# A change to a kernel

A Trainium2 kernel in Tile. Each change is traced through the code before it is run; then its result is given, and at the end why.

## The inputs

From the reference program:

~~~python
D_MODEL = 1024
BATCH = 1
SEQ = 256
DEPTH = 1
PLE_DIM = 256
EPS = 1e-6
SSD_HEADS = 16
SSD_HEAD_DIM = 64
SSD_INNER = SSD_HEADS * SSD_HEAD_DIM
SSD_GROUPS = 2
SSD_STATE = 64
SSD_CONV = 4
SSD_CHUNK = 128
SSD_CONV_CH = SSD_INNER + 2 * SSD_GROUPS * SSD_STATE
ATT_HEADS = 16
ATT_HEAD_DIM = 64
ATT_INNER = ATT_HEADS * ATT_HEAD_DIM
MOBA_BLOCK = 256
MOBA_TOPK = 3
MOBA_QCHUNK = 16
ROPE_THETA = 10000.0
IN_SPLITS = (SSD_INNER, SSD_CONV_CH, SSD_HEADS, ATT_INNER, ATT_INNER, ATT_INNER, D_MODEL, D_MODEL)
IN_WIDTH = 7440
N_GROUPS = 4
EXPERTS_PER_GROUP = 8
TOPK_IN_GROUP = 2
D_EXPERT = 256
kernel_name = "hybrid_ssd_moba_hiermoe_block"
~~~

The reference program's inputs, by name, type and shape:

~~~text
x: float32 [1, 256, 1024]
p: float32 [1, 1, 256, 256]
positions: int32 [1, 256]
attn_norm_w: float32 [1, 1024]
w_in: float32 [1, 1024, 7440]
conv_w: float32 [1, 4, 1280]
conv_b: float32 [1, 1280]
dt_bias: float32 [1, 16]
a_log: float32 [1, 16]
d_skip: float32 [1, 16]
ssd_norm_w: float32 [1, 1024]
w_ssd_out: float32 [1, 1024, 1024]
w_attn_out: float32 [1, 1024, 1024]
w_out: float32 [1, 1024, 1024]
moe_norm_w: float32 [1, 1024]
w_router_group: float32 [1, 1024, 4]
b_router_group: float32 [1, 4]
w_router_expert: float32 [1, 1024, 32]
b_router_expert: float32 [1, 32]
w_exp_gate: float32 [1, 4, 8, 1024, 256]
w_exp_up: float32 [1, 4, 8, 1024, 256]
w_exp_down: float32 [1, 4, 8, 256, 1024]
ple_norm_w: float32 [1, 1024]
w_ple: float32 [1, 256, 1024]
w_ple_gate: float32 [1, 1024, 1024]
final_norm_w: float32 [1024]
~~~

## The kernel

This version passes the check below. Parts that the changes do not touch are left out, as marked.

~~~python
from collections import deque
import numpy as np
import concourse.bass as bass
import concourse.tile as tile
from concourse import mybir
from concourse.bass import ds
F32 = mybir.dt.float32
F32R = mybir.dt.float32r
BF16 = mybir.dt.bfloat16
I32 = mybir.dt.int32
U32 = mybir.dt.uint32
AF = mybir.ActivationFunctionType
OP = mybir.AluOpType
AX = mybir.AxisListType
ET = mybir.EngineType
PSUM = bass.MemoryType.PSUM
DRAM = bass.MemoryType.DRAM
P = 128
D = 1024
S = 256
NT = S // P
NK = D // P
NE = 32
CAP = 32
PREFETCH = {100: 4, 108: 1, 130: 4, 140: 2, 150: 2, 158: 1, 168: 1, 170: 1, 171: 5}
SPLIT_AHEAD = 2
SPLIT_UNTIL = 32
LOAD_AHEAD = 4
LOAD_UNTIL = 26
NPRE = 25
FIRST = 1
SCORES_FIRST = 200
NT1 = ((6, 0), (7, 0))
OUT_ACT = 384
GU_ORDER = {(7, 1): ((0, 1, 2), (3,))}
EARLY_SPLITS = 5
SPLIT_FIRST = 260
PLE_AT = 72
EMBED_AT = 6
MAXOV = 16
EPS = 1e-6
NPAGE = 26
NQUART = 4
BIG = -1.0e30
MAGIC = 12582912.0
IN_CHUNKS = (
# ... lines 47 to 52 left out
def columns(widths):
    at, o = {}, 0
    for n, w in widths:
        at[n] = (o, w)
        o += w
    return at, o
CST, CSTW = columns((("slot1", 32), ("io32", 32), ("gid", 32), ("io16", 16), ("eid", 1), ("r32", 8)))
PAR, PARW = columns((("mnw", 8), ("pnw", 8), ("br", 36), ("even", 8)))
EARLY, EARLYW = columns((("triu", 128), ("zero", 128), ("cmask", 128), ("ones", 128), ("invf", 32),
                         ("cw", 40), ("cb", 10), ("snw", 8), ("dskip", 8), ("alog", 16), ("dtb", 16)))
CSAW = EARLY["cw"][0]
# ... lines 64 to 67 left out
    parts = []
    e = -2
    for _ in range(6):
# ... lines 71 to 76 left out
def split_row_blocks(w, cols):
    out = []
    for c0, cw in cols:
        for h in range(2):
            out.append(w[h * 512:(h + 1) * 512, c0:c0 + cw].reshape(4, P, cw).transpose(1, 0, 2).reshape(-1))
    return np.concatenate(out)
def rows_apart(w):
    e, r, c = w.shape
    return np.ascontiguousarray(w.reshape(e, r // P, P, c).transpose(0, 2, 1, 3)).reshape(e, r, c)
def feature_cols(v):
    return v.reshape(-1, P).T
def halves_apart(w):
    e, r, c = w.shape
    return np.ascontiguousarray(w.reshape(e, 2, P, 2, c // 2).transpose(0, 2, 3, 1, 4)).reshape(e, 2 * r, c // 2)
# ... lines 91 to 95 left out
    def put(n, v):
        m, d = (CST, c) if n in CST else (EARLY, ca)
        d[:, m[n][0]:m[n][0] + m[n][1]] = v
# ... lines 99 to 148 left out
def build(tc, nc, A, out):
    from contextlib import ExitStack
    with ExitStack() as ctx:
        ctx.enter_context(tc.manual_schedule(engines={ET.SP}))
        emit(ctx, tc, nc, A, out)
def emit(ctx, tc, nc, A, out):
    V, SC, PE, G, SP = nc.vector, nc.scalar, nc.tensor, nc.gpsimd, nc.sync
    kp = ctx.enter_context(tc.tile_pool(name="keep", bufs=1))
    sm = ctx.enter_context(tc.tile_pool(name="small", bufs=2))
    pgp = ctx.enter_context(tc.tile_pool(name="pages", bufs=NPAGE))
    qp = ctx.enter_context(tc.tile_pool(name="quarter", bufs=NQUART))
    psp = ctx.enter_context(tc.tile_pool(name="psum", bufs=1, space=PSUM))
    drp = ctx.enter_context(tc.tile_pool(name="dram", bufs=1, space=DRAM))
    def pg(shape, name, dt=F32):
        return pgp.tile([P] + shape, dt, tag="pg", name=name)
    def qt(shape, name, dt=F32):
        return qp.tile([P] + shape, dt, tag="qt", name=name)
    def acc(name, n=2):
        return [psp.tile([P, 512], F32, tag="acc", name=f"{name}_{i}", bufs=4) for i in range(n)]
    def ps1(shape, name, parts=P, dt=F32):
        return psp.tile([parts] + shape, dt, tag="s", name=name, bufs=2)
    def ps2(shape, name, parts=P, dt=F32):
        return psp.tile([parts] + shape, dt, tag="pt", name=name, bufs=1)
    def ps3(shape, name, parts=P):
        return psp.tile([parts] + shape, F32, tag="o", name=name, bufs=1)
    mm = lambda o, l, r, start, stop: PE.matmul(o, l, r, start=start, stop=stop, skip_group_check=True)
    def mmh(o, l, r, start, stop):
        with tc.high_priority(offset=FIRST):
            mm(o, l, r, start, stop)
    def late(f):
        return lambda *a, **k: tc.keep_in_program_order(f(*a, **k))
    cst = kp.tile([P, CSTW], F32, name="cst")
    par = kp.tile([P, PARW], F32, name="par")
    C = lambda n: cst[:, CST[n][0]:CST[n][0] + CST[n][1]]
    R = lambda n: par[:, PAR[n][0]:PAR[n][0] + PAR[n][1]]
    x_sb = pg([NT, D], "x_sb")
    early = pg([2048], "early")
    E_ = lambda n: early[:, EARLY[n][0]:EARLY[n][0] + EARLY[n][1]]
    eo = [EARLYW]
    def et(shape, parts=P):
        n = int(np.prod(shape))
        a = early[0:parts, eo[0]:eo[0] + n]
        eo[0] += n
        assert eo[0] <= 2048
        if len(shape) == 1:
            return a
        names = "abcd"[:len(shape)]
        return a.rearrange(f"p ({' '.join(names)}) -> p {' '.join(names)}", **dict(zip(names, shape)))
    xn = pg([NT, D], "xn")
    ident = kp.tile([P, P], F32, name="ident")
# ... lines 199 to 203 left out
    def spread(row, ones, name):
        for c, o in enumerate(acc(name)):
            mm(o, ones, row[0:1, 512 * c:512 * c + 512], True, True)
            SC.copy(row[:, 512 * c:512 * c + 512], o)
# ... lines 208 to 221 left out
    def w_load(b):
        n, h, src, off, cw = blocks[b]
        t = pg([4, cw], f"wr{b}")
        raws[b] = t
        tf = t.rearrange("p k c -> p (k c)")
        for o, n in ((0, 2 * cw), (2 * cw, 2 * cw)) if b == 0 else ((0, 4 * cw),):
            SP.dma_start(tf[:, o:o + n], bass.AP(tensor=A[src].tensor, offset=A[src].offset + off + o,
                                                 ap=[[4 * cw, P], [1, n]]))
    def split(hi, lo, raw, pieces, scales=None):
        n = raw.shape[1]
        if scales is not None:
            for i in range(n):
                sc = scales[:, i:i + 1]
                SC.activation(hi[:, i], raw[:, i], AF.Copy, scale=sc)
                V.scalar_tensor_tensor(lo[:, i], raw[:, i], sc, hi[:, i].bitcast(F32), op0=OP.mult, op1=OP.subtract)
            return
        st = n // pieces
        for i in range(pieces):
            split_rows(hi, lo, raw, slice(i * st, (i + 1) * st))
    def split_rows(hi, lo, raw, s):
        SC.copy(hi[:, s], raw[:, s])
        V.tensor_tensor(lo[:, s], raw[:, s], hi[:, s].bitcast(F32), op=OP.subtract)
    def w_split(b):
        cw = blocks[b][4]
        his[b], los[b] = pg([4, cw], f"wh{b}", F32R), pg([4, cw], f"wl{b}", F32R)
        with tc.high_priority(offset=SPLIT_FIRST if b > 2 else 1):
            split(his[b], los[b], raws.pop(b), 2)
# ... lines 249 to 251 left out
    pos_i = kp.tile([P, NT], I32, name="pos_i")
    rank_c = kp.tile([P, 2 * P], BF16, name="rank_c")
# ... lines 254 to 256 left out
    mhalf = kp.tile([P, 4], F32, name="mhalf")
    G.memset(xn[0:1, 1, 0:P], 1.0)
    G.memset(mhalf, -0.5)
    def rms_inv(ss, n, scale, eps, name, E=V):
        v = sm.tile([P, n], F32, name="v" + name, tag="rv")
        r = sm.tile([P, n], F32, name="r" + name, tag="rr")
        E.tensor_scalar(v, ss, scale, eps, op0=OP.mult, op1=OP.add)
        G.tensor_tensor(r, v, mhalf[:, 0:n], op=OP.pow)
        return r
    hT_hi, hT_lo = pg([NK, S], "hT_hi", F32R), pg([NK, S], "hT_lo", F32R)
    inv1 = {}
    def norm_factor(t):
        if t == 0:
            ss = sm.tile([P, 2], F32, name="ss0")
# ... lines 271 to 273 left out
            tot = sm.tile([P, 1], F32, name="tot0")
            V.tensor_tensor(tot, ss[:, 0:1], ss[:, 1:2], op=OP.add)
        else:
# ... lines 277 to 279 left out
            tot = sm.tile([P, 1], F32, name="tot1")
            SC.activation(pg([D], "sq1"), x_sb[:, t, :], AF.Square, accum_out=tot)
        inv1[t] = rms_inv(tot, 1, 1.0 / D, EPS, f"a{t}")
    def norm_scale(t):
        for j in range(2):
            s = slice(512 * j, 512 * j + 512)
            if t:
                SC.activation(xn[:, t, s], xn[:, t, s], AF.Copy, scale=inv1[t])
            else:
                V.scalar_tensor_tensor(xn[:, t, s], x_sb[:, t, s], inv1[t], anb[:, s], op0=OP.mult, op1=OP.mult)
    def norm_transpose(t, j, between=lambda: None):
        ts_ = slice(t * P, (t + 1) * P)
        pt = ps1([4, P], f"hTp{t}{j}")
        for k4 in range(4):
            k = 4 * j + k4
            PE.transpose(pt[:, k4, :], xn[:, t, k * P:(k + 1) * P], ident)
        between()
        ks = slice(4 * j, 4 * j + 4)
        SC.copy(hT_hi[:, ks, ts_], pt)
        V.tensor_tensor(hT_lo[:, ks, ts_], pt, hT_hi[:, ks, ts_].bitcast(F32), op=OP.subtract)
    start = tc.manual_schedule(engines={ET.PE, ET.Activation, ET.DVE})
    start.__enter__()
    def row_splits(b):
        his[b], los[b] = (pg([4, blocks[b][4]], f"w{i}{b}", F32R) for i in "hl")
        rows = iter(range(4))
        def some_rows():
            i = next(rows)
            split_rows(his[b], los[b], raws[b], slice(i, i + 1))
            if i == 3:
                raws.pop(b)
        return some_rows
# ... lines 311 to 320 left out
    CW = lambda tap, f: cwh[:, tap * 10 + f:tap * 10 + f + 1]
    CB = lambda f: cwh[:, 40 + f:41 + f]
    trig = {}
    def emit_trig():
        W = NT * 32
        work = pg([2048], "trig")
# ... lines 327 to 331 left out
        posf = sm.tile([P, NT], F32, name="posf", tag="posf")
# ... lines 333 to 340 left out
        V.tensor_scalar(rd, pr, MAGIC, MAGIC, op0=OP.add, op1=OP.subtract)
        V.tensor_tensor(pr, pr, rd, op=OP.subtract)
# ... lines 343 to 345 left out
        V.tensor_scalar(r2, q, MAGIC, MAGIC, op0=OP.add, op1=OP.subtract)
        V.tensor_tensor(q, q, r2, op=OP.subtract)
# ... lines 348 to 355 left out
    T = {}
# ... lines 357 to 398 left out
    def ensure(b, ahead=None):
        if ahead is None:
            ahead = SPLIT_AHEAD if b < SPLIT_UNTIL else 1
        while splitted[0] <= min(b + ahead, len(blocks) - 1):
            while loaded[0] <= min(splitted[0] + (LOAD_AHEAD if b < LOAD_UNTIL else 1), len(blocks) - 1):
                w_load(loaded[0])
                loaded[0] += 1
            w_split(splitted[0])
            splitted[0] += 1
    def conv_silu(ps, raw, u, f0, nf, name):
        for i in range(nf // 2):
            SC.copy(raw[:, 2 * i:2 * i + 2], ps[i])
        for f in range(nf):
            SC.activation(u[:, f, :], ps[f // 2][:, f % 2, :], AF.Identity, scale=CW(3, f0 + f), bias=CB(f0 + f))
        for f in range(nf):
            for d in (1, 2, 3):
                V.scalar_tensor_tensor(u[:, f, d:S], raw[:, f, 0:S - d], CW(3 - d, f0 + f), u[:, f, d:S],
                                       op0=OP.mult, op1=OP.add)
        SC.activation(raw, u, AF.Tanh)
        V.scalar_tensor_tensor(u, raw, 1.0, u, op0=OP.add, op1=OP.mult)
    def ev_bc():
        ssd_s = pg([4, 512], "ssd_s")
        T["ssd_s"] = ssd_s
        raw = ssd_s[:, 0].rearrange("p (f s) -> p f s", f=2)
        T["bc"] = ssd_s[:, 1].rearrange("p (f s) -> p f s", f=2)
        conv_silu(T.pop("ps_bc"), raw, T["bc"], 8, 2, "bc")
    def ev_x(c):
        if c == 0:
            T["xraw"] = pg([NK, S], "xraw")
            T["xs"] = pg([NK, S], "xsT")
        s = slice(4 * c, 4 * c + 4)
        conv_silu(T.pop(f"ps_x{c}"), T["xraw"][:, s], T["xs"][:, s], 4 * c, 4, f"x{c}")
        if c == 1:
            T.pop("xraw")
# ... lines 433 to 450 left out
    def ev_z(c):
        ps = T.pop(f"ps_z{c}")
        if c == 0:
            T["gz"] = pg([NK, S], "gz")
        for i in range(2):
            g = T["gz"][:, 4 * c + 2 * i:4 * c + 2 * i + 2]
            SC.activation(g, ps[i], AF.Tanh, scale=0.5)
            V.scalar_tensor_tensor(g, g, 1.0, ps[i], op0=OP.add, op1=OP.mult)
    def ev_g(n, c):
        ps = T.pop(f"ps_{n}{c}")
        if c == 0:
            T["t" + n] = pg([NK, S], "t" + n)
        for i in range(2):
            SC.activation(T["t" + n][:, 4 * c + 2 * i:4 * c + 2 * i + 2], ps[i], AF.Tanh, scale=0.5)
# ... lines 465 to 470 left out
        SC.activation(u, ab, AF.Exp, scale=-1.0)
        V.tensor_scalar(d, u, 2.0, None, op0=OP.add)
        V.reciprocal(d, d)
        V.tensor_tensor(s, u, d, op=OP.mult)
        V.tensor_tensor(z, s, s, op=OP.mult)
# ... lines 476 to 478 left out
        V.scalar_tensor_tensor(q, q, 2.0, s, op0=OP.add, op1=OP.mult)
# ... lines 480 to 486 left out
    def ssd():
# ... lines 488 to 505 left out
        scr = drp.tile([16, NT, P], F32, name="scr")
        SP.dma_start(scr, acT)
        LT = []
# ... lines 509 to 538 left out
        XC = pg([NT, D], "XC")
# ... lines 540 to 561 left out
        for _ in range(4):
# ... lines 563 to 583 left out
    def ssd_norm():
# ... lines 585 to 595 left out
        sc_ = sm.tile([P, 4], F32, name="ssqc", bufs=1)
        V.tensor_copy(sc_.rearrange("p (g t) -> p g t", g=2), pss[:, :, :, 0])
        inv = rms_inv(sc_, 4, 1.0 / 512, 4 * EPS, "ssd")
        for _ in range(3):
# ... lines 600 to 638 left out
    def attention():
# ... lines 640 to 642 left out
        def scores(f):
# ... lines 644 to 653 left out
            m, nm, su = (sm.tile([P, 4], F32, name=f"{n}{f}", tag=n, bufs=3) for n in ("m", "nm", "su"))
# ... lines 655 to 671 left out
        def trans(h):
            pt = ps2([3, P], f"eT{h}")
            for j in range(3):
                PE.transpose(pt[:, j, :], ex[h][:, j * P:(j + 1) * P], ident)
            (SC.copy if h % 2 else V.tensor_copy)(ex[h].rearrange("p (a b) -> p a b", a=3), pt)
# ... lines 677 to 702 left out
    EW = {}
    PG_ORDER = [(0, 0), (0, 1), (1, 0), (1, 1)]
    pgraw, tail = [], {}
    nload = [0]
    def expert_load(e, w):
        if w[0] == "d":
            if w != "d1":
                EW["d", e] = pg([4, 512], f"wd{e}")
            r = slice(2 * int(w[1]), 2 * int(w[1]) + 2) if w[1:] else slice(0, 4)
            SP.dma_start(EW["d", e][:, r], A["w_d"][e].rearrange("(p r) d -> p r d", r=4)[:, r])
        else:
            t = pg([NK, 256], f"w{w}{e}")
            SP.dma_start(t, A["w_" + w][e].rearrange("(p k) f -> p k f", k=NK))
            EW[w, e] = t
    def ple_load():
        tail["wple"] = pg([2, D], "wple")
        SP.dma_start(tail["wple"], A["w_ple"].rearrange("(k p) d -> p k d", p=P))
    def rows_load():
        page = pg([D + 2 * NT * 256], "rows")
        tail["pin"] = page[:, 0:NT * 256].rearrange("p (t f) -> p t f", t=NT)
        SP.dma_start(tail["pin"], A["p"].rearrange("(t p) f -> p t f", p=P))
        tail["fnw"] = page[:, NT * 256:NT * 256 + D]
        SP.dma_start(tail["fnw"][0:1], A["fnw"])
        tail["pT"] = page[:, NT * 256 + D:].rearrange("p (k s) -> p k s", k=2)
        G.memset(tail["pT"][0:1, 0, 0:P], 1.0)
    def ple_gate_load(kh, c):
        raw = pg([4, 512], f"pgr{kh}{c}")
        SP.dma_start(raw.rearrange("p k c -> p (k c)"),
                     bass.AP(tensor=A["w_pg"].tensor, offset=A["w_pg"].offset + (2 * c + kh) * P * 2048,
                             ap=[[2048, P], [1, 2048]]))
        pgraw.append(raw)
    queue = deque((expert_load, 4 * q + j, w) for q in range(NE // 4) for w in "gud" for j in range(4))
    for _ in range(4):
        queue.pop()
    queue.extend((expert_load, NE - 4 + j, w) for w in ("d0", "d1") for j in range(4))
    queue.insert(PLE_AT, (ple_load,))
    queue.insert(PLE_AT, (rows_load,))
    queue.extend((ple_gate_load, kh, c) for kh, c in PG_ORDER[:2])
    def prefetch(n):
        for _ in range(min(n, len(queue))):
            f, *a = queue.popleft()
            f(*a)
            nload[0] += 1
    sides = deque()
    def step(n=1):
        for _ in range(n):
            while sides:
                try:
                    next(sides[0])
                    break
                except StopIteration:
                    sides.popleft()
    step_no = [0]
    PRE = PREFETCH
    def tick():
        step()
        step_no[0] += 1
        prefetch(PRE.get(step_no[0], 0))
    def run(gen):
        for _ in gen:
            tick()
    b = 0
    T["dtv"] = kp.tile([P, NT, 16], F32, name="dtv")
# ... lines 766 to 854 left out
    lg = kp.tile([P, NT, 40], F32, name="lg")
    G.memset(lg[:, :, 4:8], BIG)
    mk = kp.tile([P, NT, NE], BF16, name="mk")
    comb = kp.tile([P, NT, NE], F32, name="comb")
    rk1 = kp.tile([P, NT, NE], F32, name="rk1")
    fac = kp.tile([P, NT, 2], F32, name="fac")
    nov_i = kp.tile([1, 1], I32, name="nov")
    def tn(shape, name, dt=F32, bufs=2):
        return sm.tile([P] + shape, dt, name=name, tag=name.rstrip("01"), bufs=bufs)
    half = lambda c: slice(512 * c, 512 * c + 512)
    ssm = [kp.tile([P, 2 + t], F32, name=f"ssm{t}") for t in range(NT)]
    xmT, plg, invm, top = {}, {}, {}, {}
    def x_mid(t, a, n):
        s = slice(a, a + n)
        V.scalar_tensor_tensor(x_sb[:, t, s], psos[t, a][:, 0:n], 0.5, x_sb[:, t, s],
                               op0=OP.mult, op1=OP.add)
    def x_square(t, a, n, i):
        SC.activation(qt([n], f"sqm{t}{i}"), x_sb[:, t, a:a + n], AF.Square, accum_out=ssm[t][:, i:i + 1])
    def x_trans(t, k0, n):
        pt = ps1([n, P], f"xmT{t}{k0}")
        for i in range(n):
            PE.transpose(pt[:, i, :], x_sb[:, t, (k0 + i) * P:(k0 + i + 1) * P], ident)
        xT = qt([n, P], f"xmTs{t}{k0}")
        SC.copy(xT, pt)
        for i in range(n):
            xmT[t, k0 + i] = xT[:, i]
    def x_logits(t, ks):
        if ks[0] == 0:
            plg[t] = (ps2 if t else ps3)([64], f"plg{t}")
        for k in ks:
            mm(plg[t], xmT.pop((t, k)), wrw[:, k, :], k == 0, k == NK - 1)
    def x_inv(t):
        sst = tn([1], f"sst{t}")
        V.tensor_reduce(sst, ssm[t], axis=AX.X, op=OP.add)
        invm[t] = rms_inv(sst, 1, 1.0 / D, EPS, f"m{t}")
    def x_fac(t):
        V.tensor_scalar(fac[:, t, 0:1], invm[t], 0.5, None, op0=OP.mult)
        V.scalar_tensor_tensor(fac[:, t, 1:2], invm[t], 0.5, invm[t], op0=OP.mult, op1=OP.mult)
# ... lines 893 to 916 left out
    def rank(t):
        prk = (ps2 if t else ps3)([NE], f"prk{t}")
        if t:
            mm(prk, onesb, mk[:, 0, :], True, False)
        mm(prk, trisb, mk[:, t, :], t == 0, True)
        V.scalar_tensor_tensor(rk1[:, t, :], prk, 1.0, mk[:, t, :], op0=OP.add, op1=OP.mult)
    def combine(t):
        g8, e8, oh1, oh2 = top[t]
        ng = tn([1], f"ng{t}")
        V.tensor_scalar(ng, g8[:, 0:1], -1.0, None, op0=OP.mult)
        d2 = tn([1], f"dd{t}")
        V.tensor_tensor(d2, e8[:, 1:2], e8[:, 0:1], op=OP.subtract)
        ge, gs = tn([4], f"ge{t}"), tn([1], f"gs{t}")
        SC.activation(ge, lg[:, t, 0:4], AF.Exp, bias=ng, accum_out=gs)
        SC.activation(d2, d2, AF.Exp)
        yield
        V.tensor_tensor(oh2, mk[:, t, :], oh1, op=OP.subtract)
        yield
        x_fac(t)
        yield
        V.scalar_tensor_tensor(gs, d2, 1.0, gs, op0=OP.add, op1=OP.mult)
        yield
        V.reciprocal(gs, gs)
        V.scalar_tensor_tensor(oh2, oh2, d2, oh1, op0=OP.mult, op1=OP.add)
        yield
        V.tensor_scalar(comb[:, t, :], oh2, gs, None, op0=OP.mult)
    def weave(*gens):
        gens = list(gens)
        while gens:
            for g in list(gens):
                try:
                    next(g)
                except StopIteration:
                    gens.remove(g)
    def count_rounds():
        pc = ps3([1], "ocount", parts=NE)
        for t in range(NT):
            mm(pc, mk[:, t, :], onesb[:, 0:1], t == 0, t == NT - 1)
        cnt, more, total = tn([1], "ocn0")[0:NE], tn([8], "omore", BF16, 1)[0:NE], tn([1], "ototal", F32, 1)[0:1]
        V.tensor_copy(cnt, pc)
        yield
        V.tensor_scalar(more, C("r32")[0:NE], cnt, None, op0=OP.is_lt)
        yield
        pm = ps3([8], "omorep", parts=1)
        mm(pm, onesb[0:NE, 0:1], more, True, True)
        for _ in range(4):
            yield
        V.tensor_reduce(total, pm, axis=AX.X, op=OP.add)
        yield
        V.tensor_copy(nov_i, total)
        yield
    def select(sel, q, t):
        V.tensor_tensor(sel[:, t], rk1[:, t, 4 * q:4 * q + 4, None].to_broadcast([P, 4, CAP]),
                        C("slot1")[:, None, :].to_broadcast([P, 4, CAP]), op=OP.is_equal)
    def new_sel(q):
        return sm.tile([P, NT, 4, CAP], F32, name=f"sel{q}", tag="sel", bufs=2)
    def flat(sel, t):
        return sel[:, t].rearrange("p e c -> p (e c)")
    def gather_tiles(n, name):
        return [a[:, 0:4 * n].rearrange("p (k n) -> p k n", k=4) for a in acc("gat" + name)]
    def gather_mm(pgts, t, rhs):
        for k in range(NK):
            mm(pgts[k // 4][:, k % 4, :], x_sb[:, t, k * P:(k + 1) * P], rhs, t + k % 4 == 0, t == NT - 1)
    def gather_out(dst, pgts, ks, E):
        k, n = ks[0], len(ks)
        o = pgts[k // 4][:, k % 4:k % 4 + n]
        if E is V:
            V.tensor_tensor(dst(k, k + n), o, R("mnw")[:, k:k + n, None].to_broadcast(list(o.shape)), op=OP.mult)
        else:
            for i in range(n):
                SC.activation(dst(k + i, k + i + 1)[:, 0], o[:, i], AF.Copy, scale=R("mnw")[:, k + i:k + i + 1])
    hTg = {}
    middle = tc.manual_schedule(engines={ET.PE, ET.Activation, ET.DVE, ET.Pool})
    middle.__enter__()
    ensure(b + 2), ensure(b + 3)
    out_proj(1, 0, 0, 512, range(4))
# ... lines 993 to 1008 left out
    for _ in range(5):
# ... lines 1010 to 1017 left out
    out_proj(1, 1, 768, 256, (2, 3))
    his.pop(b + 3), los.pop(b + 3)
    mT = None
    x_mid(1, 768, 256)
# ... lines 1022 to 1026 left out
    x_logits(1, range(3, 8))
    sel = new_sel(0)
    select(sel, 0, 0)
    weave(choose(1))
    pgts = gather_tiles(P, "0")
    gather_mm(pgts, 0, flat(sel, 0))
    rank(1)
    select(sel, 0, 1)
    hT0 = [qt([4, P], f"hTg0{i}") for i in range(2)]
    gather_mm(pgts, 1, flat(sel, 1))
    weave(combine(0))
    for k in (0, 4):
        gather_out(lambda a, b: hT0[a // 4][:, a % 4:a % 4 + b - a], pgts, (k, k + 1), V)
        gather_out(lambda a, b: hT0[a // 4][:, a % 4:a % 4 + b - a], pgts, (k + 2, k + 3), SC)
    hTg[0] = (lambda k: hT0[k // 4][:, k % 4]), sel
    weave(combine(1))
    prefetch(NPRE - nload[0])
    middle.__exit__(None, None, None)
    for _ in count_rounds():
        pass
    pgts = psos = wrw = None
    def gather(dst, rhs_of, n, name, E=V):
        pgts = gather_tiles(n, name)
        for t in range(NT):
            gather_mm(pgts, t, rhs_of(t))
        gather_out(dst, pgts, range(4), V)
        gather_out(dst, pgts, range(4, 8), E)
    def gather_quad(q):
        if q == 1 or q % 2 == 0:
            hTg["page"] = pg([NK, 256], f"hTg{q}")
        g, sel = hTg["page"][:, :, P * (q % 2):P * (q % 2) + P], new_sel(q)
        for t in range(NT):
            select(sel, q, t)
        gather(lambda a, b: g[:, a:b], lambda t: flat(sel, t), P, str(q), SC)
        hTg[q] = (lambda k: g[:, k]), sel
    def factors(sel, n, name):
        pf = ps3([2], "pf" + name, parts=n)
        for t in range(NT):
            mm(pf, sel(t), fac[:, t, :], t == 0, t == NT - 1)
        f = sm.tile([P, 2], F32, name="f" + name, tag="f", bufs=2)
        V.tensor_copy(f[0:n], pf)
        return f
    def hidden(pgu, f, n, name, filler=lambda: None):
        hq = qt([512], "hq" + name)
        hd = hq[:, 0:256]
        SC.activation(hd[0:n], pgu[:, 0:256], AF.Tanh, scale=f[0:n, 0:1])
        V.scalar_tensor_tensor(hd[0:n], hd[0:n], 1.0, pgu[:, 0:256], op0=OP.add, op1=OP.mult)
        V.scalar_tensor_tensor(hd[0:n], hd[0:n], f[0:n, 1:2], pgu[:, 256:512], op0=OP.mult, op1=OP.mult)
        filler()
        pt = ps2([2, n], "hdT" + name)
        for c in range(2):
            PE.transpose(pt[:, c, :], hd[0:n, c * P:(c + 1) * P], ident[0:n, 0:n])
        hT = hq[:, 256:512].rearrange("p (c n) -> p c n", c=2)
        SC.copy(hT[:, :, 0:n], pt)
        return hT
    def weights_T(sq, sw, n, name):
        pw = ps2([NT, P], "swT" + name, parts=n)
        for t in range(NT):
            PE.transpose(pw[:, t, :], sq[:, t * n:(t + 1) * n], ident)
        sw = sw.rearrange("p (t n) -> p t n", t=NT)
        SC.copy(sw[0:n], pw)
        return sw
    ys = []
    def scatter(sw, y, n, name):
        before = ys[0] if ys else x_sb
        if not ys:
            ys.append(pg([NT, D], "y_sb"))
        for t in range(NT):
            for c, po in enumerate(acc(f"sca{name}{t}")):
                s = slice(512 * c, 512 * c + 512)
                mm(po, sw[0:n, t, :], y[c][0:n], True, True)
                V.tensor_tensor(ys[0][:, t, s], before[:, t, s], po, op=OP.add)
    def combine_weights(q, sel):
        sq = qt([512], f"selw{q}")
        for t in range(NT):
            V.tensor_tensor(sq[:, t * P:(t + 1) * P].rearrange("p (e c) -> p e c", e=4), sel[:, t],
                            comb[:, t, 4 * q:4 * q + 4, None].to_broadcast([P, 4, CAP]), op=OP.mult)
        sw = weights_T(sq, sq[:, 256:512], P, str(q))
        return sw, factors(lambda t: flat(sel, t), P, str(q))
    def down(q, n, py, hT):
        for c in range(2):
            for j in range(4):
                mm(py[n][32 * j:32 * j + 32, :], hT[:, c, 32 * j:32 * j + 32],
                   EW["d", 4 * q + j][:, 2 * n + c, :], c == 0, c == 1)
        if n:
            for j in range(4):
                EW.pop(("d", 4 * q + j))
    def quad(q, filler=lambda: None):
        if q:
            gather_quad(q)
        g, sel = hTg.pop(q)
        if q % 2:
            hTg.pop("page")
        es = range(4 * q, 4 * q + 4)
        pgu = ps1([512], f"gu{q}")
        for i, w in enumerate("gu"):
            if (q, i) == (7, 1):
                sw, f = combine_weights(q, sel)
            for js in GU_ORDER.get((q, i), ((0, 1, 2, 3),)):
                for k in range(NK):
                    for j in js:
                        mm(pgu[32 * j:32 * j + 32, 256 * i:256 * i + 256], g(k)[:, 32 * j:32 * j + 32],
                           EW[w, 4 * q + j][:, k, :], k == 0, k == NK - 1)
                for j in js:
                    EW.pop((w, 4 * q + j))
                prefetch(len(js) - (q == 0))
        if q == 0:
            g = None
            hT0.clear()
        if q < 7:
            sw, f = combine_weights(q, sel)
        hT = hidden(pgu, f, P, str(q), filler)
        if q == 7:
            return sw, hT
        py = acc(f"py{q}")
        down(q, 0, py, hT), down(q, 1, py, hT)
        prefetch(4)
        y = [qt([512], f"ye{q}{c}") for c in range(2)]
        for c in range(2):
            (V.tensor_copy if c else SC.copy)(y[c], py[c])
        scatter(sw, y, P, str(q))
    def overflow_rounds():
        nov = nc.values_load(nov_i, min_val=0, max_val=MAXOV - 1,
                             skip_runtime_bounds_check_because="512 choices fill at most 15 rounds beyond the first")
        with tc.For_i(0, nov, 1) as it:
            work = qt([512], "owork")
            pc = ps2([1], "ocnt", parts=NE)
            for t in range(NT):
                mm(pc, mk[:, t, :], onesb[:, 0:1], t == 0, t == NT - 1)
            ind = work[0:NE, 0:8]
            cnt = tn([1], "ocn1")[0:NE]
            V.tensor_copy(cnt, pc)
# ... lines 1159 to 1161 left out
            V.tensor_copy(extb, ext)
            pb = ps2([1], "obase", parts=NE)
            mm(pb, trisb[0:NE, 0:NE], extb, True, True)
            base = tn([1], "obs")[0:NE]
            V.tensor_copy(base, pb)
            posr = work[0:NE, 8:16]
            V.tensor_scalar(posr, C("io16")[0:NE, 0:8], base, None, op0=OP.add)
            oh = work[0:NE, 128:128 + 8 * MAXOV].rearrange("p (r i) -> p r i", r=8)
            V.tensor_tensor(oh, C("io16")[0:NE, None, :].to_broadcast([NE, 8, MAXOV]),
                            posr[:, :, None].to_broadcast([NE, 8, MAXOV]), op=OP.is_equal)
# ... lines 1172 to 1179 left out
            mm(pl, onesb[0:NE, :], rhsb, True, True)
            lst = work[:, 64:64 + 2 * MAXOV]
            V.tensor_copy(lst, pl)
            lsi = work[0:1, 16:16 + 2 * MAXOV].bitcast(I32)
            V.tensor_copy(lsi, pl[0:1, :])
            e = nc.values_load(lsi[0:1, ds(it, 1)], engines=[ET.SP, ET.DVE], min_val=0, max_val=NE - 1,
                               skip_runtime_bounds_check_because="an index of an expert")
            cur = sm.tile([P, NT, 2], F32, name="ocur", bufs=1)
            off = sm.tile([P, 1], F32, name="ooff", bufs=1)
            V.tensor_copy(off, lst[:, ds(it + MAXOV, 1)])
            V.tensor_copy(cur[:, :, 0:1], rk1[:, :, ds(e, 1)])
            V.tensor_copy(cur[:, :, 1:2], comb[:, :, ds(e, 1)])
            so = work[:, 128:128 + NT * CAP].rearrange("p (t c) -> p t c", t=NT)
            slots = work[:, 96:96 + CAP]
            V.tensor_scalar(slots, C("slot1"), off, None, op0=OP.add)
            for t in range(NT):
                V.tensor_scalar(so[:, t], slots, cur[:, t, 0:1], None, op0=OP.is_equal)
                V.tensor_scalar(work[:, 192 + t * CAP:192 + (t + 1) * CAP], so[:, t], cur[:, t, 1:2], None, op0=OP.mult)
            g = qt([NK, CAP], "ohTg")
            gather(lambda a, b: g[:, a:b], lambda t: so[:, t], CAP, "o")
            pgu = ps1([512], "guo", parts=CAP)
            for i, w in enumerate(("w_g", "w_u")):
                for k2 in range(0, NK, 2):
                    ow = qt([2, 256], f"o{w}{k2}")
                    SP.dma_start(ow, A[w][ds(e, 1)].rearrange("a (p k) f -> p (a k) f", k=NK)[:, k2:k2 + 2, :])
                    for k in range(2):
                        mm(pgu[:, 256 * i:256 * i + 256], g[:, k2 + k, :], ow[:, k, :], k2 + k == 0, k2 + k == NK - 1)
            g = ow = None
            sw = weights_T(work[:, 192:192 + NT * CAP], work[:, 256:512], CAP, "o")
            f = factors(lambda t: so[:, t], CAP, "o")
            hT = hidden(pgu, f, CAP, "o")
            for n in range(2):
                s = slice(512 * n, 512 * n + 512)
                py = ps1([512], f"pyo{n}", parts=CAP)
                for c in range(2):
                    ow = qt([512], f"owd{n}{c}")
                    SP.dma_start(ow, A["w_d"][ds(e, 1)].rearrange("a (p r) d -> p (a r) d", r=4)[:, 2 * n + c, :])
                    mm(py, hT[:, c, 0:CAP], ow, c == 0, c == 1)
                ow = None
                y = qt([512], f"yo{n}")
                SC.copy(y[0:CAP], py)
                for t in range(NT):
                    po = acc(f"scao{n}{t}", 1)[0]
                    mm(po, sw[0:CAP, t, :], y[0:CAP], True, True)
                    V.tensor_tensor(ys[0][:, t, s], ys[0][:, t, s], po, op=OP.add)
    half = lambda c: slice(512 * c, 512 * c + 512)
    pe_ = {}
    def embed():
        pin, wple, pT = tail["pin"], tail.pop("wple"), tail["pT"]
        spread(tail["fnw"], pT[0:1, 0, 0:P], "fnw")
        ppt = ps2([2, S], "ppT")
        for k in range(2):
            for t in range(NT):
                PE.transpose(ppt[:, k, t * P:(t + 1) * P], pin[:, t, k * P:(k + 1) * P], ident)
        SC.copy(pT, ppt)
        pe_[0] = pg([NT, D], "pemb")
        for t in range(NT):
            for c in range(2):
                pp = acc(f"pp{t}{c}", 1)[0]
                for k in range(2):
                    mm(pp, pT[:, k, t * P:(t + 1) * P], wple[:, k, half(c)], k == 0, k == 1)
# ... lines 1241 to 1247 left out
    y_sb = ys[0]
    pe_ = pe_[0]
    end = tc.manual_schedule(engines={ET.PE, ET.Activation, ET.DVE, ET.Pool})
    end.__enter__()
    po = {}
    def scatter7(t, c):
        po[t, c] = acc(f"sca7{t}{c}", 1)[0]
        mm(po[t, c], sw[:, t, :], y[c], True, True)
    def add7(t, c):
        V.tensor_tensor(y_sb[:, t, half(c)], y_sb[:, t, half(c)], po.pop((t, c)), op=OP.add)
    x3_hi, x3_lo = pg([NK, S], "x3_hi", F32R), pg([NK, S], "x3_lo", F32R)
    def x3_T(t, j):
        pt = ps1([4, P], f"x3T{t}{j}")
        for k4 in range(4):
            k = 4 * j + k4
            PE.transpose(pt[:, k4, :], y_sb[:, t, k * P:(k + 1) * P], ident)
        d = (slice(None), slice(4 * j, 4 * j + 4), slice(t * P, (t + 1) * P))
        return d, pt
    def x3_out(d, pt):
        SC.copy(x3_hi[d], pt)
        V.tensor_tensor(x3_lo[d], pt, x3_hi[d].bitcast(F32), op=OP.subtract)
    gw = {}
    def gate_hi(kh, c, rows):
        if (kh, c) not in gw:
            gw[kh, c] = [pg([4, 512], f"pg{i}{kh}{c}", F32R) for i in "hl"]
        raw = pgraw[PG_ORDER.index((kh, c))]
        for i in rows:
            SC.activation(gw[kh, c][0][:, i], raw[:, i], AF.Copy, scale=R("pnw")[:, 4 * kh + i:4 * kh + i + 1])
    def gate_lo(kh, c, rows):
        hi, lo = gw[kh, c]
        raw = pgraw[PG_ORDER.index((kh, c))]
        for i in rows:
            sc = R("pnw")[:, 4 * kh + i:4 * kh + i + 1]
            V.scalar_tensor_tensor(lo[:, i], raw[:, i], sc, hi[:, i].bitcast(F32), op0=OP.mult, op1=OP.subtract)
    def gate_rows(kh, c, rows):
        gate_hi(kh, c, rows)
        gate_lo(kh, c, rows)
    pgate = {}
    def ple_gate(t, a, n, kh, passes=((0, 1, 2),)):
        if (t, a) not in pgate:
            pgate[t, a] = acc(f"pgate{t}{a}", 1)[0] if a < 768 else ps3([512], "pgateq")
        o = pgate[t, a][:, 0:n]
        ts_, s = slice(t * P, (t + 1) * P), slice(a % 512, a % 512 + n)
        hi, lo = gw[kh, a // 512]
        for ps in passes:
            for k4 in range(4):
                k = 4 * kh + k4
                for p in ps:
                    mm(o, (x3_lo if p == 1 else x3_hi)[:, k, ts_], (lo if p == 2 else hi)[:, k4, s],
                       k == p == 0, k == NK - 1 and p == 2)
    inv3 = {}
    def inverse3(t):
        ss = tn([1], f"ss3{t}")
        SC.activation(junk[:, t], y_sb[:, t, :], AF.Square, accum_out=ss)
        inv = rms_inv(ss, 1, 1.0 / D, EPS, f"p{t}")
        inv3[t] = tn([1], f"hinv{t}")
        V.tensor_scalar(inv3[t], inv, 0.5, None, op0=OP.mult)
    fnw = tail["fnw"]
    fin, ssf, fac3 = {}, {}, {}
    def gated(t, a, n):
        if t not in fin:
            fin[t], ssf[t] = pg([2, D], f"fin{t}"), []
        SC.activation(fin[t][:, 0, a:a + n], pgate[t, a][:, 0:n], AF.Tanh, scale=inv3[t])
    def add_gated(t, a, n, between=lambda: None):
        s = slice(a, a + n)
        th = fin[t][:, 0, s]
        V.scalar_tensor_tensor(th, th, 1.0, pe_[:, t, s], op0=OP.add, op1=OP.mult)
        between()
        V.tensor_tensor(y_sb[:, t, s], y_sb[:, t, s], th, op=OP.add)
    def squares(t, a, n):
        s = slice(a, a + n)
        ssf[t].append(tn([1], f"ssf{t}{a}", F32, 1))
        SC.activation(fin[t][:, 0, s], y_sb[:, t, s], AF.Square, accum_out=ssf[t][-1])
    def mean_square(t, i):
        u = tn([1], f"vf{t}{i}")
        V.tensor_scalar(u, ssf[t][i], 1.0 / D, fac3[t] if i else EPS, op0=OP.mult, op1=OP.add)
        fac3[t] = u
    def out_factor(t):
        r = tn([1], f"rf{t}")
        G.tensor_tensor(r, fac3[t], mhalf[:, 0:1], op=OP.pow)
        return r
    def times_fnw(t, a, n, E):
        s = slice(a, a + n)
        E.tensor_tensor(fin[t][:, 1, s], y_sb[:, t, s], fnw[:, s], op=OP.mult)
    def put_out(t, inv):
        for s in (slice(0, OUT_ACT), slice(OUT_ACT, D)):
            o = fin[t][:, 0, s]
            if s.start:
                V.tensor_scalar(o, fin[t][:, 1, s], inv, None, op0=OP.mult)
            else:
                SC.activation(o, fin[t][:, 1, s], AF.Copy, scale=inv)
            SP.dma_start(out[t * P:(t + 1) * P, s], o)
    sw, hT = quad(7)
    py = acc("py7")
    y = [qt([512], f"ye7{c}") for c in range(2)]
    for c in range(2):
        down(7, c, py, hT)
        (V.tensor_copy if c else SC.copy)(y[c], py[c])
        for t in range(NT):
            scatter7(t, c)
            add7(t, c)
    hT = None
    gate_hi(0, 0, range(4))
    end.__exit__(None, None, None)
    sw = y = None
    overflow_rounds()
    ple_gate_load(*PG_ORDER[2]), ple_gate_load(*PG_ORDER[3])
    end = tc.manual_schedule(engines={ET.PE, ET.Activation, ET.DVE, ET.Pool})
    end.__enter__()
    d00 = x3_T(0, 0)
    d10 = x3_T(1, 0)
    x3_out(*d00)
    gate_lo(0, 0, (0, 1))
    x3_out(*d10)
    gate_lo(0, 0, (2, 3))
    gate_hi(0, 1, range(4))
    ple_gate(0, 0, 512, 0, ((0, 1), (2,)))
    d01 = x3_T(0, 1)
    ple_gate(1, 0, 512, 0, ((0, 2), (1,)))
    d11 = x3_T(1, 1)
    gate_lo(0, 1, (0, 1))
    x3_out(*d01)
    gate_lo(0, 1, (2, 3))
    ple_gate(0, 512, 512, 0)
    x3_out(*d11)
    ple_gate(1, 512, 256, 0), ple_gate(1, 768, 256, 0)
    gate_rows(1, 0, range(4))
# ... lines 1375 to 1408 left out
def kernel(**inputs):
    import concourse.bacc as bacc
    from concourse.bass_utils import run_bass_kernel_spmd
    nc = bacc.Bacc("TRN2", target_bir_lowering=False, num_devices=1, dynamic_dma_scratch_size=128)
    arrays = lay_out(inputs)
    aps = {n: nc.dram_tensor("in_" + n, v.shape, mybir.dt.from_np(v.dtype), kind="ExternalInput").ap()
           for n, v in arrays.items()}
    out = nc.dram_tensor("out", (S, D), F32, kind="ExternalOutput").ap()
    with tile.TileContext(nc, schedule_with_timeline_sim=True) as tc:
        build(tc, nc, aps, out)
    r = run_bass_kernel_spmd(nc, [{"in_" + n: np.ascontiguousarray(v) for n, v in arrays.items()}], core_ids=[0])
    return r.results[0]["out"].reshape(1, S, D)
~~~

## The check

Each version is built for the chip and then run in the instruction-level simulator with its race detector on. The run must end, and the outputs must be finite and agree with the reference within bounds. A version can fail by a data race, a semaphore race, a deadlock, NaN or inf, wrong values, a read of memory that it has not written, or a refusal by the build. The simulator fills memory that was never written with NaN and refuses most reads of bytes that still belong to an earlier tile. Tile gives a tile its slot at its first write; tiles of one tag take their slots in the order in which the code first writes them, while other ready work may be reordered; a deadlock over slots is found when the kernel is built. The race detector takes semaphore waits and drains, with what follows from them, as order. Queue order serves between TensorE's matmuls and transposes, except in the row-tile case below; on another engine it does not order a compute instruction's write after an earlier compute instruction's read, whatever the distance. It also counts as data races, when nothing orders them, two engines on one PSUM bank and 32-partition quadrant, reads included; two matmuls from different row tiles of one tiling mode into one bank and quadrant; and two Pool instructions in which different Q7 cores both read or both write the same 16 partitions, the cores being counted from each operand's start partition. A wait on an engine's compute instruction covers its earlier compute instructions. Most reads of SBUF or PSUM bytes last written under another tensor's name are refused, padding included.

## Change 1, to the kernel above

~~~diff
--- before.py
+++ after.py
@@ -27,12 +27,11 @@
 SPLIT_UNTIL = 32
 LOAD_AHEAD = 4
 LOAD_UNTIL = 26
-NPRE = 25
+NPRE = 24
 FIRST = 1
 SCORES_FIRST = 200
 NT1 = ((6, 0), (7, 0))
 OUT_ACT = 384
-GU_ORDER = {(7, 1): ((0, 1, 2), (3,))}
 EARLY_SPLITS = 5
 SPLIT_FIRST = 260
 PLE_AT = 72
@@ -711,9 +710,10 @@
             r = slice(2 * int(w[1]), 2 * int(w[1]) + 2) if w[1:] else slice(0, 4)
             SP.dma_start(EW["d", e][:, r], A["w_d"][e].rearrange("(p r) d -> p r d", r=4)[:, r])
         else:
-            t = pg([NK, 256], f"w{w}{e}")
-            SP.dma_start(t, A["w_" + w][e].rearrange("(p k) f -> p k f", k=NK))
-            EW[w, e] = t
+            if w[1:] != "1":
+                EW[w[0], e] = pg([NK, 256], f"w{w[0]}{e}")
+            r = slice(4 * int(w[1]), 4 * int(w[1]) + 4) if w[1:] else slice(0, NK)
+            SP.dma_start(EW[w[0], e][:, r], A["w_" + w[0]][e].rearrange("(p k) f -> p k f", k=NK)[:, r])
     def ple_load():
         tail["wple"] = pg([2, D], "wple")
         SP.dma_start(tail["wple"], A["w_ple"].rearrange("(k p) d -> p k d", p=P))
@@ -732,12 +732,12 @@
                              ap=[[2048, P], [1, 2048]]))
         pgraw.append(raw)
     queue = deque((expert_load, 4 * q + j, w) for q in range(NE // 4) for w in "gud" for j in range(4))
-    for _ in range(4):
+    for _ in range(8):
         queue.pop()
-    queue.extend((expert_load, NE - 4 + j, w) for w in ("d0", "d1") for j in range(4))
+    queue.extend((expert_load, NE - 4 + j, w) for w in ("u0", "u1", "d0", "d1") for j in range(4))
     queue.insert(PLE_AT, (ple_load,))
     queue.insert(PLE_AT, (rows_load,))
-    queue.extend((ple_gate_load, kh, c) for kh, c in PG_ORDER[:2])
+    queue.extend((ple_gate_load, kh, c) for kh, c in PG_ORDER)
     def prefetch(n):
         for _ in range(min(n, len(queue))):
             f, *a = queue.popleft()
@@ -959,8 +959,7 @@
         yield
         pm = ps3([8], "omorep", parts=1)
         mm(pm, onesb[0:NE, 0:1], more, True, True)
-        for _ in range(4):
-            yield
+        yield
         V.tensor_reduce(total, pm, axis=AX.X, op=OP.add)
         yield
         V.tensor_copy(nov_i, total)
@@ -974,8 +973,8 @@
         return sel[:, t].rearrange("p e c -> p (e c)")
     def gather_tiles(n, name):
         return [a[:, 0:4 * n].rearrange("p (k n) -> p k n", k=4) for a in acc("gat" + name)]
-    def gather_mm(pgts, t, rhs):
-        for k in range(NK):
+    def gather_mm(pgts, t, rhs, ks=range(NK)):
+        for k in ks:
             mm(pgts[k // 4][:, k % 4, :], x_sb[:, t, k * P:(k + 1) * P], rhs, t + k % 4 == 0, t == NT - 1)
     def gather_out(dst, pgts, ks, E):
         k, n = ks[0], len(ks)
@@ -1033,7 +1032,12 @@
     rank(1)
     select(sel, 0, 1)
     hT0 = [qt([4, P], f"hTg0{i}") for i in range(2)]
-    gather_mm(pgts, 1, flat(sel, 1))
+    count = count_rounds()
+    next(count), next(count)
+    gather_mm(pgts, 1, flat(sel, 1), range(4))
+    next(count)
+    gather_mm(pgts, 1, flat(sel, 1), range(4, 8))
+    weave(count)
     weave(combine(0))
     for k in (0, 4):
         gather_out(lambda a, b: hT0[a // 4][:, a % 4:a % 4 + b - a], pgts, (k, k + 1), V)
@@ -1042,8 +1046,7 @@
     weave(combine(1))
     prefetch(NPRE - nload[0])
     middle.__exit__(None, None, None)
-    for _ in count_rounds():
-        pass
+    count = None
     pgts = psos = wrw = None
     def gather(dst, rhs_of, n, name, E=V):
         pgts = gather_tiles(n, name)
@@ -1066,13 +1069,12 @@
         f = sm.tile([P, 2], F32, name="f" + name, tag="f", bufs=2)
         V.tensor_copy(f[0:n], pf)
         return f
-    def hidden(pgu, f, n, name, filler=lambda: None):
-        hq = qt([512], "hq" + name)
+    def hidden(pgu, f, n, name, hq=None):
+        hq = qt([512], "hq" + name) if hq is None else hq
         hd = hq[:, 0:256]
         SC.activation(hd[0:n], pgu[:, 0:256], AF.Tanh, scale=f[0:n, 0:1])
         V.scalar_tensor_tensor(hd[0:n], hd[0:n], 1.0, pgu[:, 0:256], op0=OP.add, op1=OP.mult)
         V.scalar_tensor_tensor(hd[0:n], hd[0:n], f[0:n, 1:2], pgu[:, 256:512], op0=OP.mult, op1=OP.mult)
-        filler()
         pt = ps2([2, n], "hdT" + name)
         for c in range(2):
             PE.transpose(pt[:, c, :], hd[0:n, c * P:(c + 1) * P], ident[0:n, 0:n])
@@ -1087,15 +1089,16 @@
         SC.copy(sw[0:n], pw)
         return sw
     ys = []
+    def first_sums():
+        ys.append(pg([NT, D], "y_sb"))
+        for t in range(NT):
+            SC.copy(ys[0][:, t], x_sb[:, t])
     def scatter(sw, y, n, name):
-        before = ys[0] if ys else x_sb
-        if not ys:
-            ys.append(pg([NT, D], "y_sb"))
         for t in range(NT):
             for c, po in enumerate(acc(f"sca{name}{t}")):
                 s = slice(512 * c, 512 * c + 512)
                 mm(po, sw[0:n, t, :], y[c][0:n], True, True)
-                V.tensor_tensor(ys[0][:, t, s], before[:, t, s], po, op=OP.add)
+                V.tensor_tensor(ys[0][:, t, s], ys[0][:, t, s], po, op=OP.add)
     def combine_weights(q, sel):
         sq = qt([512], f"selw{q}")
         for t in range(NT):
@@ -1111,7 +1114,7 @@
         if n:
             for j in range(4):
                 EW.pop(("d", 4 * q + j))
-    def quad(q, filler=lambda: None):
+    def quad(q):
         if q:
             gather_quad(q)
         g, sel = hTg.pop(q)
@@ -1122,20 +1125,24 @@
         for i, w in enumerate("gu"):
             if (q, i) == (7, 1):
                 sw, f = combine_weights(q, sel)
-            for js in GU_ORDER.get((q, i), ((0, 1, 2, 3),)):
-                for k in range(NK):
-                    for j in js:
-                        mm(pgu[32 * j:32 * j + 32, 256 * i:256 * i + 256], g(k)[:, 32 * j:32 * j + 32],
-                           EW[w, 4 * q + j][:, k, :], k == 0, k == NK - 1)
-                for j in js:
-                    EW.pop((w, 4 * q + j))
-                prefetch(len(js) - (q == 0))
+            for k in range(NK):
+                for j in range(4):
+                    mm(pgu[32 * j:32 * j + 32, 256 * i:256 * i + 256], g(k)[:, 32 * j:32 * j + 32],
+                       EW[w, 4 * q + j][:, k, :], k == 0, k == NK - 1)
+            for j in range(4):
+                EW.pop((w, 4 * q + j))
+            if (q, i) == (0, 0):
+                first_sums()
+                overflow_rounds()
+                prefetch(4)
+            else:
+                prefetch(4 - (q == 0))
         if q == 0:
             g = None
             hT0.clear()
         if q < 7:
             sw, f = combine_weights(q, sel)
-        hT = hidden(pgu, f, P, str(q), filler)
+        hT = hidden(pgu, f, P, str(q))
         if q == 7:
             return sw, hT
         py = acc(f"py{q}")
@@ -1148,8 +1155,10 @@
     def overflow_rounds():
         nov = nc.values_load(nov_i, min_val=0, max_val=MAXOV - 1,
                              skip_runtime_bounds_check_because="512 choices fill at most 15 rounds beyond the first")
+        page = pg([4, 512], "opage")
         with tc.For_i(0, nov, 1) as it:
-            work = qt([512], "owork")
+            work, hq, y = (page[:, i] for i in range(3))
+            g = page[:, 3, 0:256].rearrange("p (k c) -> p k c", k=NK)
             pc = ps2([1], "ocnt", parts=NE)
             for t in range(NT):
                 mm(pc, mk[:, t, :], onesb[:, 0:1], t == 0, t == NT - 1)
@@ -1195,28 +1204,26 @@
             for t in range(NT):
                 V.tensor_scalar(so[:, t], slots, cur[:, t, 0:1], None, op0=OP.is_equal)
                 V.tensor_scalar(work[:, 192 + t * CAP:192 + (t + 1) * CAP], so[:, t], cur[:, t, 1:2], None, op0=OP.mult)
-            g = qt([NK, CAP], "ohTg")
             gather(lambda a, b: g[:, a:b], lambda t: so[:, t], CAP, "o")
-            pgu = ps1([512], "guo", parts=CAP)
+            pgu = acc("guo", 1)[0][0:CAP]
             for i, w in enumerate(("w_g", "w_u")):
                 for k2 in range(0, NK, 2):
                     ow = qt([2, 256], f"o{w}{k2}")
                     SP.dma_start(ow, A[w][ds(e, 1)].rearrange("a (p k) f -> p (a k) f", k=NK)[:, k2:k2 + 2, :])
                     for k in range(2):
                         mm(pgu[:, 256 * i:256 * i + 256], g[:, k2 + k, :], ow[:, k, :], k2 + k == 0, k2 + k == NK - 1)
-            g = ow = None
+            ow = None
             sw = weights_T(work[:, 192:192 + NT * CAP], work[:, 256:512], CAP, "o")
             f = factors(lambda t: so[:, t], CAP, "o")
-            hT = hidden(pgu, f, CAP, "o")
+            hT = hidden(pgu, f, CAP, "o", hq)
             for n in range(2):
                 s = slice(512 * n, 512 * n + 512)
-                py = ps1([512], f"pyo{n}", parts=CAP)
+                py = acc(f"pyo{n}", 1)[0][0:CAP]
                 for c in range(2):
                     ow = qt([512], f"owd{n}{c}")
                     SP.dma_start(ow, A["w_d"][ds(e, 1)].rearrange("a (p r) d -> p (a r) d", r=4)[:, 2 * n + c, :])
                     mm(py, hT[:, c, 0:CAP], ow, c == 0, c == 1)
                 ow = None
-                y = qt([512], f"yo{n}")
                 SC.copy(y[0:CAP], py)
                 for t in range(NT):
                     po = acc(f"scao{n}{t}", 1)[0]
@@ -1340,26 +1347,29 @@
     sw, hT = quad(7)
     py = acc("py7")
     y = [qt([512], f"ye7{c}") for c in range(2)]
-    for c in range(2):
-        down(7, c, py, hT)
-        (V.tensor_copy if c else SC.copy)(y[c], py[c])
-        for t in range(NT):
-            scatter7(t, c)
-            add7(t, c)
-    hT = None
-    gate_hi(0, 0, range(4))
-    end.__exit__(None, None, None)
-    sw = y = None
-    overflow_rounds()
-    ple_gate_load(*PG_ORDER[2]), ple_gate_load(*PG_ORDER[3])
-    end = tc.manual_schedule(engines={ET.PE, ET.Activation, ET.DVE, ET.Pool})
-    end.__enter__()
+    def y7(c):
+        SC.copy(y[c][:, 0:256], py[c][:, 0:256])
+        V.tensor_copy(y[c][:, 256:512], py[c][:, 256:512])
+    down(7, 0, py, hT)
+    y7(0)
+    for t in range(NT):
+        scatter7(t, 0)
+        add7(t, 0)
+    down(7, 1, py, hT)
     d00 = x3_T(0, 0)
     d10 = x3_T(1, 0)
+    y7(1)
     x3_out(*d00)
+    gate_hi(0, 0, (0, 1))
+    for t in range(NT):
+        scatter7(t, 1)
+    x3_out(*d10)
+    gate_hi(0, 0, (2, 3))
     gate_lo(0, 0, (0, 1))
-    x3_out(*d10)
+    for t in range(NT):
+        add7(t, 1)
     gate_lo(0, 0, (2, 3))
+    hT = sw = y = py = None
     gate_hi(0, 1, range(4))
     ple_gate(0, 0, 512, 0, ((0, 1), (2,)))
     d01 = x3_T(0, 1)
~~~

### Trace

1. Hunks in order.
- Constants: `NPRE` 25 to 24; `GU_ORDER` dropped.
- `expert_load`: g/u may load in two row halves, tag "pg".
- `queue`: u of the last quad becomes "u0","u1"; all four gate loads are queued.
- `count_rounds`: one yield around `pm` instead of four; now runs inside `middle`, split around the second `gather_mm`, which gains `ks`. Tag "o".
- `hidden`: no filler, optional `hq`.
- `first_sums` writes `y_sb` from `x_sb`; `scatter` always adds into it.
- `quad`: the order loop is gone; after gate matmuls of q=0 come `first_sums`, `overflow_rounds`, `prefetch(4)`.
- `overflow_rounds`: `opage` (tag "pg") holds work, hq, y, g; pgu and py move from tag "s" to "acc".
- Tail: the loop and second `end` entry go; `y7` copies each half on a different engine; x3 and gate steps interleave.

2. `expert_load`. For "u0", `w[1:] != "1"` holds, so a page is made and rows 0:4 loaded; "u1" loads rows 4:8 of `EW["u", e]`. For plain "g", `w[1:]` is empty, so the page is made and r is 0:8. "d1" still takes the first branch. Every row of the page is written.

3. Are all rows loaded before the matmuls are traced? The queue holds 96-8+16+2+4 = 110. Popped: 24 before quad 0, then 4+3+4 = 11 in quad 0 (35), then 12 in each of quads 1 to 6 (107). Positions: 72 for q0 to q5, rows and ple to 74, q6 to 86, q7 g to 90, u0 to 94, u1 to 98, d0 to 102, d1 to 106, gate pages to 110. So u1 and d1 are issued before quad 7. `PG_ORDER.index` still matches the append order.

4. Pages, 26 slots. Does `opage` overflow them? Before quad 0 there are 24 weights and `x_sb`: 25. The gate matmuls end four: 21. `y_sb` 22, `opage` 23; its last use is in the loop and the name is local, so 22 afterwards; `prefetch(4)` makes 26. After u: -4+3 = 25; after d: -4+4 = 25. `hTg1` makes 26. The steady state stays at 26.
After q5, 95 pops leave rows, ple, 12 of q6, 4 g and 4 u: 22, plus x and y: 24; `hTg6` and `pemb` give at most 26. In q6 each gate, up and down stage frees four before adding 1, 3 and 1 pages. Quad 7's gate matmuls free four. No cycle over pages follows.

5. Quarter slots, 4. `hT0` holds two until the gate and up matmuls of quad 0 have read it. The loop draws only `ow` from "qt" in the printed lines, since work, hq, y and g are slices of `opage`. Each `ow` ends with its matmuls. The old loop needed more at once, which is why the page was introduced. Lines 1159 to 1161 and 1172 to 1179 are left out; no guess at them.

6. PSUM in the loop. `pgu` of quad 0 holds a slot of "s" with gate sums in columns 0 to 255. The loop no longer uses "s". In "acc": gather tiles 2, done at `gather_out`; then guo 1, pyo 1, scao at most 2. Even with python names kept, the most is 4 (`pgu`, `py`, an old and a new `po`). Afterwards the u group starts with k==0 in the same bank. The Trainium skill's PSUM page says `first_mm` clears bits, not data, over the bank and quadrants; the gate groups are complete, so their sums survive.

7. `opage` contents. Is a byte read unwritten? `g` is [128,8,32] from 256 columns, filled by `gather_out` over k 0..7 before the matmuls. `hq`: `hd[0:32]` is written by the tanh before it is read; `hT` has n = 128 but only 0:32 is written and only `hT[:, c, 0:CAP]` is read. `y[0:CAP]` is copied before each scatter; n=1 rewrites it after n=0's matmuls, a tracked write-after-read. The printed slices of work keep their offsets. Between trips the default back edge is a full barrier. The tile's first write lies inside the loop; all its reads do too, so zero trips leave nothing to read.

8. Inputs of the earlier loop. `rk1` from `rank`, `comb` and `fac` from `combine(0)` and `combine(1)`, and `mk` from `choose` all precede `middle.__exit__`. `x_sb` is final after `x_mid(1, 768, 256)`. `ys[0]` is fully written by `first_sums` (two rows of 1024) before the loop's adds. Sums differ only in order. `overflow_rounds` is defined below `quad`, but is looked up at the call; the call of `quad` for q=0 lies in left-out lines, after `embed` by position.

9. `count_rounds` woven in. First `next`: pc matmuls and the copy of cnt; second: `more`. PE runs four gather matmuls; third `next`: `pm`, whose "o" slot waits for the cnt copy, earlier on DVE; then the other four. `weave(count)` reduces and writes `nov_i` before any `values_load`. In `gather_mm`, ks 0..3 and 4..7 fill separate banks, and t=1 has start False throughout, so both halves accumulate. PE and DVE wait only on earlier items of each other.

10. Tail. `y7` lets ScalarE and VectorE read one bank of `py[c]`. The PSUM page counts such reads as a collision if simultaneous; the two reads are of one tile, and Tile serializes same-bank accesses of two engines within a tensor. Both halves precede `scatter7`. Slots of "acc": py0, py1, two po; the column-1 po take two of those freed by `y7(0)` and `add7(t, 0)`. The "s" slots go to d00 and d10 once `hidden` has read pgu.

11. Does the tail order form a cycle? PE: down 1, x3 d00, d10, scatter column 1, gates. d00 needs `add7(0, 0)`, already issued on DVE. Scatter column 1 needs `y7(1)`, which on ACT and DVE precedes the x3 copies. `add7(t, 1)` comes before `gate_lo(0, 0, (2, 3))`, and its matmuls precede `ple_gate` on PE. `gate_lo` rows follow their `gate_hi` rows. d01 and d11 read column 1 after `add7(t, 1)`. "s" slots for d01 wait on `x3_out(*d00)`, already issued. Four pgate tiles fit after py and po end. No cycle.

12. Weighing. Nothing found fails. The riskiest new access is `opage`, first written inside the runtime loop while 24 weight pages are out; the freed gate pages (`EW.pop((w, 4 * q + j))` before `overflow_rounds()`) and the loop barrier close it. Remaining doubt lies in left-out calls and loop lines. Forecast: it passes.

Verdict before the run: it passes the check (chance of passing: 80 in 100).

### Result

The version passed the check. It also gave the right result on a Trainium2 chip.

## Why change 1 passed

A near version deadlocked:

~~~text
DeadlockException: Deadlock detected!
Tile sel2_3715 (needed by I-3716, InstTensorTensor from kernel.py::968) is waiting for a slot of tag 'sel' of pool 'small' (bufs=2); all of that tag's slots are held by sel0_3145, sel1_3545.
Tile guo_3359 (needed by I-3287, BassTileLoopBlock from kernel.py::1159) is waiting for a slot of tag 's' of pool 'psum' (bufs=2); only 1 of that tag's slots is held (by gu0_3243), but this control-flow block can't start until as many are free as its body uses.
If the tiles on a line above must be live at the same time, raise bufs= for their tag or give some of them another tag.
[cut]
~~~

From that version to this one:

~~~diff
--- before.py
+++ after.py
@@ -1206,5 +1206,5 @@
                 V.tensor_scalar(work[:, 192 + t * CAP:192 + (t + 1) * CAP], so[:, t], cur[:, t, 1:2], None, op0=OP.mult)
             gather(lambda a, b: g[:, a:b], lambda t: so[:, t], CAP, "o")
-            pgu = ps1([512], "guo", parts=CAP)
+            pgu = acc("guo", 1)[0][0:CAP]
             for i, w in enumerate(("w_g", "w_u")):
                 for k2 in range(0, NK, 2):
@@ -1219,5 +1219,5 @@
             for n in range(2):
                 s = slice(512 * n, 512 * n + 512)
-                py = ps1([512], f"pyo{n}", parts=CAP)
+                py = acc(f"pyo{n}", 1)[0][0:CAP]
                 for c in range(2):
                     ow = qt([512], f"owd{n}{c}")
~~~

The risky place is tag "s" (bufs=2) once `overflow_rounds()` runs inside quad 0, between its gate and up matmuls. `pgu = ps1([512], f"gu{q}")` then holds one slot across the loop: `hidden`, which reads it, is issued afterwards.

The near version kept `pgu = ps1([512], "guo", parts=CAP)` and the `pyo` tiles on "s". Its message says "only 1 of that tag's slots is held (by gu0_3243)", and that the block "can't start until as many are free as its body uses". With one of two held and the start refused, the body must use two. The held slot is freed only by work behind the loop. The wait of `sel2` is likely a consequence, since `sel0` is last read in the later `combine_weights`.

`acc("guo", 1)[0][0:CAP]` and `acc(f"pyo{n}", 1)[0][0:CAP]` keep the body off "s". "acc" has four slots; the quad's gather tiles are read out before the loop, and `py0` comes after it, so nothing printed holds one across it. In the earlier passing kernel the same "s" lines were safe because the loop followed `quad(7)`, whose `pgu` was finished. The deciding rule, that a block needs all the slots its body takes to be free at the start, comes from the message.

The trace in hindsight. Step 6 decided it: `pgu` of quad 0 holds an "s" slot, "The loop no longer uses "s"", and the loop's "acc" tiles recount to at most four. It did not state that the block needs all the slots its body takes to be free at its start.

Step 12 is false in "while 24 weight pages are out": four gate pages are popped before the loop and the refill follows it, so 20 are out, making 23 pages with `x_sb`, `y_sb` and `opage`, as step 4 counted.

Step 5's "which is why the page was introduced" is a guess at motive. Steps 5, 7 and 8 rest partly on left-out lines; the pass settles that those lines do not break the build or the check. The chip run gave right results too.

To carry over. To carry over: when a runtime loop is moved between the first write and the last read of a tile that its body does not use, and the tile's slot is freed only by work that has to come behind the loop, count for each tag the slots that tile holds against all the slots the loop body takes, since the block starts only when that many are free.
